# A change to a kernel

A Trainium2 kernel in Tile. Each change is traced through the code before it is run; then its result is given, and at the end why.

## The inputs

From the reference program:

~~~python
D_MODEL = 1024
BATCH = 1
SEQ = 2048
DEPTH = 1
HEAD_DIM = 64
HEADS_PER_GROUP = 8
ATTN_GROUPS = ((128, 1), (512, 4), (2048, 16))
N_GROUPS = len(ATTN_GROUPS)
N_ATTN_HEADS = N_GROUPS * HEADS_PER_GROUP
ATTN_WIDTH = HEADS_PER_GROUP * HEAD_DIM
QKV_WIDTH = N_GROUPS * 3 * ATTN_WIDTH
BLOCK = 128
POOL_WINDOWS = (2, 4, 8, 16)
POOL_GROUPS = len(POOL_WINDOWS)
POOL_WIDTH = D_MODEL // 2
PGW = POOL_WIDTH // POOL_GROUPS
NUM_BUCKETS = 32
MAX_DISTANCE = 2048
EPS = 1e-6
SPLIT_SIZES = (QKV_WIDTH, ATTN_WIDTH, POOL_WIDTH, POOL_WIDTH, D_MODEL, D_MODEL)
SPLIT_POINTS = (QKV_WIDTH,
                QKV_WIDTH + ATTN_WIDTH,
                QKV_WIDTH + ATTN_WIDTH + POOL_WIDTH,
                QKV_WIDTH + ATTN_WIDTH + 2 * POOL_WIDTH,
                QKV_WIDTH + ATTN_WIDTH + 2 * POOL_WIDTH + D_MODEL)
IN_WIDTH = QKV_WIDTH + ATTN_WIDTH + 2 * POOL_WIDTH + 2 * D_MODEL
kernel_name = "hybrid_dilated_attn_pool_gated_block"
def setup_inputs(seed: int = 0) -> dict:
    key = jax.random.key(seed)
    ks = jax.random.split(key, 14)
    f32 = jnp.float32
    nrm = lambda k, shape, s: (jax.random.normal(k, shape, f32) * s).astype(f32)
    return {
        "x": nrm(ks[0], (BATCH, SEQ, D_MODEL), 1.0),
        "c": nrm(ks[1], (BATCH, D_MODEL), 1.0),
        "norm_g": 1.0 + nrm(ks[2], (DEPTH, D_MODEL), 0.05),
        "w_ada": nrm(ks[3], (DEPTH, D_MODEL, 3 * D_MODEL), 0.5 * D_MODEL ** -0.5),
        "b_ada": nrm(ks[4], (DEPTH, 3 * D_MODEL), 0.01),
        "w_in": nrm(ks[5], (DEPTH, D_MODEL, IN_WIDTH), D_MODEL ** -0.5),
        "pool_w": nrm(ks[6], (DEPTH, POOL_GROUPS, PGW, PGW), PGW ** -0.5),
        "pool_scale": 1.0 + nrm(ks[7], (DEPTH, POOL_WIDTH), 0.1),
        "w_attn_br": nrm(ks[8], (DEPTH, ATTN_WIDTH, D_MODEL), ATTN_WIDTH ** -0.5),
        "w_pool_br": nrm(ks[9], (DEPTH, POOL_WIDTH, D_MODEL), POOL_WIDTH ** -0.5),
        "w_out": nrm(ks[10], (DEPTH, D_MODEL, D_MODEL), D_MODEL ** -0.5),
        "rel_bias": nrm(ks[11], (NUM_BUCKETS, N_ATTN_HEADS), 0.5),
        "final_g": 1.0 + nrm(ks[12], (D_MODEL,), 0.05),
    }
def setup_inputs(seed=0):
    import zlib
    import numpy as np
    out = dict(_drawn_inputs(seed))
    spreads = {}
    factors = {'norm_g': 3.259, 'b_ada': 8.0}
    for name, (base, spread) in spreads.items():
        noise = np.random.default_rng([zlib.crc32(name.encode()), seed]).standard_normal(out[name].shape)
        drawn = base * np.exp(spread * noise) if base else spread * noise
        out[name] = __import__('jax').numpy.asarray(drawn.astype(out[name].dtype))
    for name, factor in factors.items():
        out[name] = (out[name] * factor).astype(out[name].dtype)
    return out
~~~

## The kernel

This version passes the check below.

~~~python
from contextlib import ExitStack
from itertools import chain, islice
import numpy as np
import concourse.bass as bass
import concourse.tile as tile
from concourse import mybir
from concourse.masks import make_identity
from concourse._compat import with_exitstack
F32 = mybir.dt.float32
F32R = mybir.dt.float32r
AF = mybir.ActivationFunctionType
ALU = mybir.AluOpType
AX = mybir.AxisListType
PSUM = bass.MemoryType.PSUM
DRAM = bass.MemoryType.DRAM
P = 128
S = 2048
D = 1024
HALF = 1024
KC = D // P
NH = 8
EPS = 1e-6
NEG = -1e30
OFF_Z, OFF_U, OFF_ZP, OFF_GA, OFF_GP = 4608, 5120, 5632, 6144, 7168
WINS = (2, 4, 8, 16)
STEP = (1, 4, 8)
NHIST = (1, 4, 8)
GORDER = (1, 2, 0)
PAD = 16
FW = 383
RW = 132
NBIG = 34
def buckets():
    n = np.arange(S + 1)
    nf = np.maximum(n, 1).astype(np.float32)
    large = 16 + (np.log(nf / np.float32(16)) / np.float32(np.log(S / 16)) * np.float32(16)).astype(np.int32)
    return np.where(n < 16, n, np.minimum(large, 31))
def bucket_table():
    bucket = buckets()
    tab = np.zeros((33, 3, FW), np.float32)
    for g in range(3):
        for s in range(FW):
            e = 255 - s
            if 0 <= e <= (128, 128, 256)[g] and (g < 2 or e % 2 == 0):
                tab[bucket[e * STEP[g]], g, s] = 1.0
            else:
                tab[32, g, s] = NEG
    return tab
def prev_masks():
    k, q = np.arange(P)[:, None], np.arange(P)[None]
    return np.concatenate([k > q, (k + q) % 2 == 1], axis=1).astype(np.float32)
def stream():
    seq = []
    for hp in range(4):
        for g in GORDER:
            b = g * 1536 + hp * P
            seq += [("in", b + 512, "col"), ("in", b, "col"), ("in", b + 1024, "col")]
    seq += [("in", OFF_U + c * P, "col") for c in range(4)]
    seq += [("in", OFF_ZP + c * P, "col") for c in range(4)]
    for off, br in ((OFF_GP, "pbr"), (OFF_GA, "abr")):
        if br == "abr":
            seq += [("in", OFF_Z + c * P, "col") for c in range(4)]
        for u in range(4):
            seq += [("in", off + u * 256, "col"), (br, u * 256, "wide0"), ("in", off + u * 256 + P, "col")]
    seq += [("out", n * 256, k) for n in range(4) for k in ("wide0", "wide1")]
    return seq
def pack_weights(w):
    res = []
    for src, c0, kind in stream():
        a = w[src].reshape(-1, P, w[src].shape[1])
        if kind == "col":
            a = a[:, :, c0:c0 + P]
        else:
            k0 = 4 * int(kind[-1])
            a = a[k0:k0 + 4, :, c0:c0 + 256]
        res.append(a.transpose(1, 0, 2).reshape(P, 1024))
    return np.stack(res)
def tview(ap, g, t):
    if g == 0:
        return ap[:, t * P:(t + 1) * P]
    if g == 1:
        n, r = divmod(t, 4)
        return ap[:, 512 * n + r:512 * (n + 1):4]
    return ap[:, t::8]
def by_tile(ap, g):
    return ap if g == 0 else ap.rearrange("p (i r) -> p r i", r=STEP[g])
def kslot(g, t):
    if g == 1:
        n, r = divmod(t, 4)
        return r * 256 + n * P
    return t * P
def run(*gens):
    for g in gens:
        for _ in g:
            pass
def weave(main, n_main, side, n_side, skip=0):
    done = 0
    for i, _ in enumerate(main):
        while i >= skip and done < (i + 1 - skip) * n_side // (n_main - skip):
            done += 1
            next(side, None)
def mixed(main, side):
    for _ in main:
        next(side, None)
        yield
@with_exitstack
def block_kernel(ctx: ExitStack, tc: tile.TileContext, x, cols, b_gate, w_ada, wpk, pool_w, rel_bias, final_g, onehot,
                 cntw, prevs, out):
    nc = tc.nc
    const = ctx.enter_context(tc.tile_pool(name="const", bufs=1))
    big = ctx.enter_context(tc.tile_pool(name="big", bufs=NBIG))
    wp = ctx.enter_context(tc.tile_pool(name="wp", bufs=1))
    att = ctx.enter_context(tc.tile_pool(name="att", bufs=2))
    sm = ctx.enter_context(tc.tile_pool(name="sm", bufs=4))
    dram = ctx.enter_context(tc.tile_pool(name="dram", bufs=1, space=DRAM))
    ps_mm = ctx.enter_context(tc.tile_pool(name="ps_mm", bufs=2, space=PSUM))
    ps_qk = ctx.enter_context(tc.tile_pool(name="ps_qk", bufs=2, space=PSUM))
    ps_t = ctx.enter_context(tc.tile_pool(name="ps_t", bufs=1, space=PSUM))
    ps_o = ctx.enter_context(tc.tile_pool(name="ps_o", bufs=1, space=PSUM))
    et = mybir.EngineType
    start = ExitStack()
    start.enter_context(tc.manual_schedule(engines={et.PE, et.SP, et.DVE, et.Activation, et.Pool}))
    cnt = [0]
    pending_stores = []
    freed = []
    def store(dst, src, wait=4):
        pending_stores.append([wait, dst, src])
    def tick(n=1):
        for p in pending_stores:
            p[0] -= n
        freed[:] = [i - 1 for i in freed]
        while freed and freed[0] <= 0:
            freed.pop(0)
            fetch_part()
        while pending_stores and pending_stores[0][0] <= 0:
            _, dst, src = pending_stores.pop(0)
            nc.sync.dma_start(out=dst, in_=src)
    def b4(dtype=F32, name="b", n=HALF):
        cnt[0] += 1
        return big.tile([P, n], dtype, name=f"{name}{cnt[0]}", tag="b")
    def mm():
        return ps_mm.tile([P, HALF], F32, name="mm", tag="mm")
    def tp():
        return ps_t.tile([P, 512], F32, name="tp", tag="tp")
    seq = stream()
    n_blocks = len(seq)
    first_out = n_blocks - 8
    order = (list(range(n_blocks)) + list(range(first_out, n_blocks))) * 2
    raws, parts, state = {}, {}, {"raw": 0, "part": 0, "used": 0}
    def fetch_raw():
        i = state["raw"]
        if i < len(order):
            t = wp.tile([P, HALF], F32, name="wraw", tag="wraw", bufs=2)
            nc.sync.dma_start(out=t, in_=wpk[order[i]])
            raws[i] = t
            state["raw"] += 1
    def fetch_part(copy=nc.vector.tensor_copy):
        i = state["part"]
        if i >= 2 * len(order):
            return
        b, q = divmod(i, 2)
        raw = raws[b][:, q * 512:(q + 1) * 512]
        hi = wp.tile([P, 512], F32R, name="whi", tag="whi", bufs=6)
        lo = wp.tile([P, 512], F32R, name="wlo", tag="wlo", bufs=6)
        copy(out=hi, in_=raw)
        nc.gpsimd.tensor_tensor(out=lo, in0=raw, in1=hi.bitcast(F32), op=ALU.subtract)
        parts[i] = (hi, lo)
        state["part"] += 1
        if q == 1:
            del raws[b]
            fetch_raw()
    def take(kind):
        b = state["used"]
        state["used"] += 1
        assert seq[order[b]][2] == kind, (seq[order[b]], kind)
        n = P if kind == "col" else 256
        res = []
        for q in range(2):
            hi, lo = parts.pop(2 * b + q)
            res += [(hi[:, i:i + n], lo[:, i:i + n]) for i in range(0, 512, n)]
        return res
    def free():
        freed.append(2)
    def split(dst_hi, dst_lo, src, eng=nc.gpsimd):
        nc.scalar.copy(out=dst_hi, in_=src)
        eng.tensor_tensor(out=dst_lo, in0=src, in1=dst_hi.bitcast(F32), op=ALU.subtract)
    def mm3(ps, wparts, mparts, csl=slice(0, P), frees=True):
        nk = len(wparts)
        for k in range(nk):
            whi, wlo = wparts[k][0][:, csl], wparts[k][1][:, csl]
            mhi, mlo = mparts[k]
            for j, (w, m) in enumerate(((whi, mhi), (whi, mlo), (wlo, mhi))):
                for n in range(2):
                    nc.tensor.matmul(ps[:, n * 512:(n + 1) * 512], lhsT=w, rhs=m[:, n * 512:(n + 1) * 512],
                                     start=(k == 0 and j == 0), stop=(k == nk - 1 and j == 2))
            if frees and k in (nk // 2 - 1, nk - 1):
                free()
            tick()
            yield
    ident = const.tile([P, P], F32, name="ident")
    make_identity(nc, ident)
    ones = const.tile([P, P], F32, name="ones")
    nc.vector.memset(ones, 1.0)
    col = const.tile([P, 36], F32, name="col")
    nc.sync.dma_start(out=col, in_=cols)
    c_col, ng_col, bsh_col, bsc_col, psc_col = (col[:, a:b] for a, b in ((0, 8), (8, 16), (16, 24), (24, 32), (32, 36)))
    cw = const.tile([P, 4, 16], F32, name="cw")
    prevm = const.tile([P, 2, P], mybir.dt.bfloat16, name="prevm")
    mhalf = const.tile([P, 1], F32, name="mhalf")
    nc.vector.memset(mhalf, -0.5)
    def load_x(h, p, dst):
        nc.sync.dma_start(out=dst, in_=x[h * HALF + p * P:h * HALF + (p + 1) * P, :])
    def rstd(ssq, eng=nc.vector):
        ms = sm.tile([P, 1], F32, name="ms")
        eng.tensor_scalar(out=ms, in0=ssq, scalar1=1.0 / D, scalar2=EPS, op0=ALU.mult, op1=ALU.add)
        r = sm.tile([P, 1], F32, name="r")
        nc.gpsimd.tensor_tensor(out=r, in0=ms, in1=mhalf, op=ALU.pow)
        return r
    def new_x(h, p):
        xt = b4(name="x")
        load_x(h, p, xt)
        return xt
    def x_norm(xt):
        junk = att.tile([P, D], mybir.dt.bfloat16, name="junk", tag="l", bufs=3)
        ssq = sm.tile([P, 1], F32, name="ssq")
        nc.scalar.activation(out=junk, in_=xt, func=AF.Square, accum_out=ssq)
        r = rstd(ssq, nc.gpsimd)
        nc.vector.tensor_scalar(out=xt, in0=xt, scalar1=r, scalar2=None, op0=ALU.mult)
        return xt
    btab = dram.tile([3, NH, P, 256], F32, name="btab")
    fd = dram.tile([3, NH, FW], F32, name="fd")
    rb = const.tile([33, 24], F32, name="rb")
    nc.vector.memset(rb, 1.0)
    nc.sync.dma_start(out=rb[0:32, :], in_=rel_bias)
    oh = b4(name="oh")
    oh2 = b4(name="oh")
    nc.sync.dma_start(out=oh[0:33, :2 * FW], in_=onehot[:, :2 * FW])
    nc.sync.dma_start(out=oh2[0:33, :FW], in_=onehot[:, 2 * FW:])
    def offset_rows():
        for g in range(3):
            src = oh2[0:33, :FW] if g == 2 else oh[0:33, g * FW:(g + 1) * FW]
            ps = bank(g)
            nc.tensor.matmul(ps[0:NH, :FW], lhsT=rb[:, g * NH:(g + 1) * NH], rhs=src, start=True, stop=True)
            f = b4(name="fs")[:NH, :FW]
            nc.scalar.copy(out=f, in_=ps[0:NH, :FW])
            nc.sync.dma_start(out=fd[g], in_=f)
    def bias_tables():
        for g in GORDER:
            src = bass.AP(tensor=fd.tensor, offset=fd.offset + g * NH * FW + 127, ap=[[FW, NH], [-1, P], [1, 256]])
            nc.sync.dma_start(out=btab[g], in_=src)
    wav = w_ada.rearrange("(k p) n -> p k n", p=P)
    def bank(i):
        if i % 4 < 2:
            return ps_qk.tile([P, 512], F32, name="hp", tag="qk")
        return tp() if i % 4 == 2 else ps_o.tile([P, 512], F32, name="ops", tag="ops")
    def transposed_x(tiles, p0, hp_):
        n = len(tiles) * P
        for k in range(KC):
            ps = bank(k)
            for j, xt in enumerate(tiles):
                nc.tensor.transpose(ps[:, j * P:(j + 1) * P], xt[:, k * P:(k + 1) * P], ident)
            if len(hp_) == k:
                hp_.append((b4(F32R, "hhi"), b4(F32R, "hlo")))
            hi, lo = (t[:, p0 * P:p0 * P + n] for t in hp_[k])
            t = att.tile([P, 512], F32, name="hraw", tag="l", bufs=3)[:, :n]
            nc.scalar.activation(out=t, in_=ps[:, :n], func=AF.Identity, scale=gmul[:, k:k + 1],
                                 bias=shift_c[:, k:k + 1])
            nc.vector.tensor_copy(out=hi, in_=t)
            (nc.gpsimd if k % 2 else nc.vector).tensor_tensor(out=lo, in0=t, in1=hi.bitcast(F32), op=ALU.subtract)
            yield
    xT = [b4(name="xT") for _ in range(KC)]
    def raw_x(q, k):
        ps = bank(k)
        for j in range(4):
            nc.tensor.transpose(ps[:, j * P:(j + 1) * P], xs[4 * q + j][:, k * P:(k + 1) * P], ident)
        nc.scalar.copy(out=xT[k][:, q * 512:(q + 1) * 512], in_=ps)
    shift_c = const.tile([P, KC], F32, name="shift_c")
    scale_c = const.tile([P, KC], F32, name="scale_c")
    gmul = const.tile([P, KC], F32, name="gmul")
    hparts = []
    xs = [new_x(0, p) for p in range(8)]
    def ada_load(b):
        ts = []
        for q in range(4):
            t = b4(name="wada")
            for j in range(2):
                nc.sync.dma_start(out=t.rearrange("p (k j n) -> p k j n", j=2, n=256)[:, :, j, :],
                                  in_=wav[:, 2 * q:2 * q + 2, j * D + b * 256:j * D + b * 256 + 256])
            ts.append(t)
        return ts
    def ada_add(acc, t, k):
        if k == 0:
            nc.vector.tensor_scalar(out=acc, in0=t, scalar1=c_col[:, 0:1], scalar2=None, op0=ALU.mult)
        else:
            nc.vector.scalar_tensor_tensor(out=acc, in0=t, scalar=c_col[:, k:k + 1], in1=acc, op0=ALU.mult, op1=ALU.add)
    def ada_sum(ts, acc, ks):
        for k in ks:
            ada_add(acc, ts[k // 2][:, (k % 2) * 512:(k % 2) * 512 + 512], k)
    def ada_columns(b, acc):
        ps = bank(2 + b % 2)
        for i in range(4):
            nc.tensor.matmul(ps[:, i:i + 1], lhsT=acc[:, i * P:(i + 1) * P], rhs=ones[:, 0:1], start=(i == 0),
                             stop=(i == 3))
        bs = slice(2 * b, 2 * b + 2)
        nc.vector.tensor_tensor(out=scale_c[:, bs], in0=ps[:, 2:4], in1=bsc_col[:, bs], op=ALU.add)
        nc.vector.scalar_tensor_tensor(out=gmul[:, bs], in0=scale_c[:, bs], scalar=1.0, in1=ng_col[:, bs], op0=ALU.add,
                                       op1=ALU.mult)
        nc.vector.tensor_tensor(out=shift_c[:, bs], in0=ps[:, 0:2], in1=bsh_col[:, bs], op=ALU.add)
    def h_chunk(k, eng):
        t = xT[k]
        nc.scalar.activation(out=t, in_=t, func=AF.Identity, scale=gmul[:, k:k + 1], bias=shift_c[:, k:k + 1])
        hi, lo = b4(F32R, "hhi"), b4(F32R, "hlo")
        nc.scalar.copy(out=hi, in_=t)
        eng.tensor_tensor(out=lo, in0=t, in1=hi.bitcast(F32), op=ALU.subtract)
        hparts.append((hi, lo))
    def tile_constants():
        pm = b4(name="pm", n=2 * P)
        nc.sync.dma_start(out=pm, in_=prevs)
        nc.gpsimd.tensor_copy(out=prevm.rearrange("k m q -> k (m q)"), in_=pm)
    def next_h(hp_, tiles):
        for p in range(0, 8, 2):
            for i, _ in enumerate(transposed_x(tiles[p:p + 2], p, hp_)):
                if p and p < 6 and i in (3, 4):
                    x_norm(tiles[p + i - 1])
                yield
            if p < 4:
                tiles += [new_x(1, p + 4), new_x(1, p + 5)]
    kh = [[dram.tile([NHIST[g], P, 2, P], F32, name=f"kh{g}_{q}") for q in range(4)] for g in range(3)]
    vh = [[dram.tile([NHIST[g], P, P], F32, name=f"vh{g}_{q}") for q in range(4)] for g in range(3)]
    attn_d = [dram.tile([P, 4, HALF], F32, name=f"attn_d{h}") for h in range(2)]
    rows = [[dram.tile([HALF, 2, RW], F32, name=f"rows{h}_{q}") for q in range(4)] for h in range(2)]
    ucar = const.tile([P, 4, PAD], F32, name="ucar")
    gate_d = dram.tile([P, D], F32, name="gate_d")
    def first_unit(res):
        g = GORDER[0]
        blocks = [ada_load(0)]
        fetch_raw()
        fetch_raw()
        for b in range(1, 4):
            blocks.append(ada_load(b))
        accs = [b4(name="ada")[:, :512] for _ in range(4)]
        for p in range(6):
            x_norm(xs[p])
        for k in range(2):
            raw_x(0, k)
        x_norm(xs[6])
        ada_sum(blocks[0], accs[0], range(2))
        for k in range(2, 4):
            raw_x(0, k)
        x_norm(xs[7])
        for k in range(4, 8):
            raw_x(0, k)
        offset_rows()
        ada_sum(blocks[0], accs[0], range(2, 8))
        for k in range(8):
            raw_x(1, k)
        ada_columns(0, accs[0])
        for _ in range(6):
            fetch_part()
        ada_sum(blocks[1], accs[1], range(2))
        wts = [take("col") for _ in range(3)]
        kp, qp = mm(), mm()
        vp = [ps_qk.tile([P, 512], F32, name="vp", tag="qk") for _ in range(2)]
        dsts = [[kp[:, :512], kp[:, 512:]], [qp[:, :512], qp[:, 512:]], vp]
        def products(k, bs):
            hhi, hlo = hparts[k]
            for b in bs:
                whi, wlo = wts[b][k]
                for j, (w, m) in enumerate(((whi, hhi), (whi, hlo), (wlo, hhi))):
                    for n in range(2):
                        nc.tensor.matmul(dsts[b][n], lhsT=w, rhs=m[:, n * 512:(n + 1) * 512],
                                         start=(k == 0 and j == 0), stop=(k == KC - 1 and j == 2))
        for b in range(4):
            h_chunk(2 * b, nc.gpsimd if 0 < b < 3 else nc.vector)
            if b < 3:
                ada_sum(blocks[b + 1], accs[b + 1], range(4 if b else 2, 8))
            if b < 2:
                ada_sum(blocks[b + 2], accs[b + 2], range(4))
            h_chunk(2 * b + 1, nc.gpsimd if b < 3 else nc.vector)
            if 0 < b < 3:
                ada_columns(b + 1, accs[b + 1])
            products(2 * b, range(2))
            if b == 0:
                ada_columns(b + 1, accs[b + 1])
            products(2 * b, range(2, 3))
            tick()
            products(2 * b + 1, range(3))
            if b % 2:
                for _ in range(3):
                    free()
            tick()
        tick()
        bias_tables()
        nc.sync.dma_start(out=cw, in_=cntw)
        put_k(0, g, 0, kp, res)
        put_q(g, qp, res)
        vT = res["vT"] = b4(name="vT")
        for n in range(2):
            nc.scalar.copy(out=vT.rearrange("p (r n i) -> p n r i", r=4, n=2)[:, n],
                           in_=vp[n].rearrange("p (i r) -> p r i", r=4))
        load_bias(g, 0, res)
    def by_slot(t, g):
        return t if g == 0 else t.rearrange("p (r i) -> p r i", r=STEP[g])
    def put_k(h, g, hp, ps, res):
        nh = NHIST[g]
        khi, klo = b4(F32R, "khi"), b4(F32R, "klo")
        nc.scalar.copy(out=by_slot(khi, g), in_=by_tile(ps, g))
        nc.vector.tensor_tensor(out=by_slot(klo, g), in0=by_tile(ps, g), in1=by_slot(khi, g).bitcast(F32),
                                op=ALU.subtract)
        if h == 0:
            for i, t in enumerate((khi, klo)):
                if g == 1:
                    src = t.rearrange("p (r n i) -> p r n i", r=4, n=2)[:, :, 1, :]
                else:
                    src = t[:, HALF - nh * P:].rearrange("p (t i) -> p t i", i=P)
                store(kh[g][hp][:, :, i, :].rearrange("t p i -> p t i"), src.bitcast(F32))
        res["k"] = khi, klo
    def put_q(g, ps, res):
        qhi, qlo = b4(F32R, "qhi"), b4(F32R, "qlo")
        nc.scalar.activation(out=by_slot(qhi, g), in_=by_tile(ps, g), func=AF.Copy, scale=0.125)
        nc.vector.scalar_tensor_tensor(out=by_slot(qlo, g), in0=by_tile(ps, g), scalar=0.125,
                                       in1=by_slot(qhi, g).bitcast(F32), op0=ALU.mult, op1=ALU.subtract)
        res["q"] = qhi, qlo
    def load_bias(g, hp, res):
        bt = res["bias"] = att.tile([P, 2, 256], F32, name="bias", tag="bias", bufs=2)
        nc.sync.dma_start(out=bt, in_=btab[g, 2 * hp:2 * hp + 2].rearrange("h q k -> q h k"))
    def unit(h, g, hp, hparts, res):
        ps = mm()
        yield from mm3(ps, take("col"), hparts)
        put_k(h, g, hp, ps, res)
        ps = mm()
        yield from mm3(ps, take("col"), hparts)
        put_q(g, ps, res)
        load_bias(g, hp, res)
        ps = mm()
        yield from mm3(ps, take("col"), hparts)
        vT = res["vT"] = b4(name="vT")
        nc.scalar.copy(out=by_slot(vT, g), in_=by_tile(ps, g))
    def attention(h, g, hp, res):
        ks, qs = res["k"], res["q"]
        v = b4(name="v")
        vcur = [v[:, t * P:(t + 1) * P] for t in range(8)]
        bt = res["bias"]
        edge = lambda t: g == 2 or (g == 1 and t < 4) or (g == 0 and t == 0)
        st = [{} for _ in range(8)]
        if g == 0:
            attnT = b4(name="attnT")
        def prefetch(t):
            if t >= 8:
                return
            d = st[t]
            d["prev"] = None
            if h == 1 and edge(t):
                ht = {0: 0, 1: t % 4, 2: t}[g]
                d["kh"] = att.tile([P, 2, 256], F32R, name="khist", tag="khist", bufs=3)
                nc.sync.dma_start(out=d["kh"][:, :, 0:P].bitcast(F32), in_=kh[g][hp][ht])
                k0 = kslot(g, t)
                for i in range(2):
                    nc.sync.dma_start(out=d["kh"][:, i, P:256].bitcast(F32), in_=ks[i][:, k0:k0 + P].bitcast(F32))
                d["prev"] = att.tile([P, P], F32, name="vhist", tag="vhist", bufs=4)
                nc.sync.dma_start(out=d["prev"], in_=vh[g][hp][ht])
            elif not edge(t):
                d["prev"] = vcur[t - (1, 4)[g]]
        def flip(q):
            ps = tp()
            for t in range(4 * q, 4 * q + 4):
                k0 = kslot(g, t)
                nc.tensor.transpose(ps[:, (t % 4) * P:(t % 4) * P + P], res["vT"][:, k0:k0 + P], ident)
            nc.scalar.copy(out=v[:, q * 512:(q + 1) * 512], in_=ps)
            for t in range(4 * q, 4 * q + 4) if h == 0 else ():
                i = t - 8 + NHIST[g]
                if i >= 0 and g < 2:
                    store(vh[g][hp][i], vcur[t])
                elif i >= 0:
                    for j in range(2):
                        store(vh[g][hp][i][1 - j::2], vcur[t][j::2])
        def logits(t):
            d = st[t]
            if g == 0:
                d["row3"] = sm.tile([P, 3, RW], F32, name="row3", tag="row3", bufs=5)
                nc.sync.dma_start(out=d["row3"][:, 0:2, :], in_=rows[h][hp][t * P:(t + 1) * P])
                d["rw"] = d["row3"][:, 2, :]
            else:
                d["rw"] = sm.tile([P, RW], F32, name="row", tag="row", bufs=5)
            nk = d["nk"] = P if h == 0 and edge(t) else 256
            l = d["l"] = att.tile([P, 2, 256], F32, name="l", tag="l", bufs=3)
            rw = d["rw"]
            k0 = kslot(g, t)
            if nk == P:
                keys = [k[:, k0:k0 + P] for k in ks]
            elif not edge(t):
                keys = [k[:, k0 - P:k0 + P] for k in ks]
            else:
                keys = [d["kh"][:, i, :] for i in range(2)]
            qt = [q[:, k0:k0 + P] for q in qs]
            qks = [ps_qk.tile([P, 512], F32, name="qk", tag="qk") for _ in range(2)]
            for j, (qi, ki) in enumerate(((0, 0), (1, 0), (0, 1))):
                for i in range(2):
                    a = slice(64 * i, 64 * i + 64)
                    nc.tensor.matmul(qks[i][:, :nk], lhsT=qt[qi][a], rhs=keys[ki][a], start=(j == 0), stop=(j == 2))
            nm = rw[:, 128:130]
            for i in range(2):
                nc.vector.tensor_tensor_reduce(out=l[:, i, :nk], in0=qks[i][:, :nk], in1=bt[:, i, 256 - nk:],
                                               scale=-1.0, scalar=1e38, op0=ALU.add, op1=ALU.min,
                                               accum_out=nm[:, i:i + 1])
            for i in range(2):
                nc.scalar.activation(out=l[:, i, :nk], in_=l[:, i, :nk], func=AF.Exp, scale=-1.0,
                                     bias=nm[:, i:i + 1], accum_out=rw[:, 130 + i:131 + i])
            if nk == 256:
                prev, cur = l[:, :, 0:P], l[:, :, P:256]
                if g < 2:
                    d["far"] = sm.tile([P, 2], F32, name="far")
                    junk = att.tile([P, P], mybir.dt.bfloat16, name="dot", tag="dot", bufs=1)
                    nc.vector.tensor_tensor(out=cur, in0=cur, in1=prev, op=ALU.add)
                    for i in range(2):
                        nc.vector.tensor_tensor_reduce(out=junk, in0=prev[:, i, :], in1=ident, scale=1.0, scalar=0.0,
                                                       op0=ALU.mult, op1=ALU.add, accum_out=d["far"][:, i:i + 1])
                else:
                    for i in range(2):
                        nc.vector.tensor_tensor(out=cur[:, :, i::2], in0=cur[:, :, i::2], in1=prev[:, :, 1 - i::2],
                                                op=ALU.add)
        def transposed(t):
            d = st[t]
            nk = d["nk"]
            pps = tp()[:, :256].rearrange("p (i q) -> p i q", i=2)
            for i in range(2):
                nc.tensor.transpose(pps[:, i, :], d["l"][:, i, nk - P:nk], ident)
            pT = d["pT"] = att.tile([P, 2, 2, P], F32, name="pT", tag="pT", bufs=2)
            nc.scalar.copy(out=pT[:, 1], in_=pps)
            if nk == 256:
                m = prevm[:, g // 2, :].unsqueeze(1).broadcast_to([P, 2, P])
                nc.gpsimd.tensor_tensor(out=pT[:, 0], in0=pT[:, 1], in1=m, op=ALU.mult)
                nc.gpsimd.tensor_tensor(out=pT[:, 1], in0=pT[:, 1], in1=pT[:, 0], op=ALU.subtract)
                if g < 2:
                    vd = d["vd"] = att.tile([P, P], F32, name="vd", tag="vd", bufs=2)
                    nc.gpsimd.tensor_tensor(out=vd, in0=d["prev"], in1=vcur[t], op=ALU.subtract)
        def output(t):
            d = st[t]
            ops = ps_o.tile([P, 512], F32, name="ops", tag="ops")
            full = d["nk"] == 256
            vs = [(1, vcur[t])] + ([(0, d["prev"])] if full else [])
            for i in range(2):
                hs = slice(i * 64, (i + 1) * 64)
                for b, vv in vs:
                    nc.tensor.matmul(ops[:, hs], lhsT=d["pT"][:, b, i, :], rhs=vv[:, hs], start=(b == 1),
                                     stop=(b == 0 or not full))
            rw = d["rw"]
            if full and g < 2:
                for i in range(2):
                    hs = slice(i * 64, (i + 1) * 64)
                    nc.vector.scalar_tensor_tensor(out=rw[:, hs], in0=d["vd"][:, hs], scalar=d["far"][:, i:i + 1],
                                                   in1=ops[:, hs], op0=ALU.mult, op1=ALU.add)
            else:
                nc.vector.tensor_copy(out=rw[:, 0:P], in_=ops[:, :P])
            if g:
                dst = rows[h][hp][:, g - 1, :]
                if g == 1:
                    n, r = divmod(t, 4)
                    dst = dst[512 * n + r:512 * (n + 1):4, :]
                else:
                    dst = dst[t::8, :]
                store(dst, rw, 2)
                return
            row = d["row3"]
            nm, den = row[:, :, 128:130], row[:, :, 130:132]
            mn = sm.tile([P, 1, 2], F32, name="mn")
            nc.vector.tensor_reduce(out=mn.rearrange("p o h -> p (o h)"), in_=nm.rearrange("p g h -> p h g"),
                                    axis=AX.X, op=ALU.min)
            e = sm.tile([P, 3, 2], F32, name="e")
            nc.vector.tensor_tensor(out=e, in0=mn.broadcast_to([P, 3, 2]), in1=nm, op=ALU.subtract)
            nc.scalar.activation(out=e, in_=e, func=AF.Exp)
            wd = sm.tile([P, 3, 2], F32, name="wd")
            nc.vector.tensor_tensor(out=wd, in0=e, in1=den, op=ALU.mult)
            sd = sm.tile([P, 1, 2], F32, name="sd")
            nc.vector.tensor_reduce(out=sd.rearrange("p o h -> p (o h)"), in_=wd.rearrange("p g h -> p h g"),
                                    axis=AX.X, op=ALU.add)
            nc.vector.reciprocal(out=sd, in_=sd)
            nc.vector.tensor_tensor(out=e, in0=e, in1=sd.broadcast_to([P, 3, 2]), op=ALU.mult)
            ov = row[:, :, 0:P].rearrange("p g (h c) -> p g h c", c=64)
            nc.vector.tensor_tensor(out=ov, in0=ov, in1=e.unsqueeze(3).broadcast_to([P, 3, 2, 64]), op=ALU.mult)
            nc.vector.tensor_tensor(out=row[:, 0, 0:P], in0=row[:, 0, 0:P], in1=row[:, 1, 0:P], op=ALU.add)
            nc.vector.tensor_tensor(out=row[:, 0, 0:P], in0=row[:, 0, 0:P], in1=row[:, 2, 0:P], op=ALU.add)
        def joined(t):
            aps = tp() if t < 7 else ps_o.tile([P, 512], F32, name="ops", tag="ops")
            nc.tensor.transpose(aps[:, :P], st[t]["row3"][:, 0, 0:P], ident)
            nc.scalar.copy(out=attnT[:, t * P:(t + 1) * P], in_=aps[:, :P])
        prefetch(0)
        prefetch(1)
        yield
        for s in range(12):
            if s < 8:
                prefetch(s + 2)
                logits(s)
                yield
            if s < 2:
                flip(s)
                yield
            if 1 <= s < 9:
                transposed(s - 1)
                yield
            if 2 <= s < 10:
                output(s - 2)
                yield
            if g == 0 and 4 <= s:
                joined(s - 4)
                yield
        if g == 0:
            store(attn_d[h][:, hp, :], attnT)
    def sigmoid(ps):
        s = b4(name="sg")
        nc.scalar.activation(out=s, in_=ps, func=AF.Sigmoid)
        return s
    def msplit(m, eng=nc.gpsimd):
        hi, lo = b4(F32R, "mhi"), b4(F32R, "mlo")
        nc.scalar.copy(out=hi, in_=m)
        eng.tensor_tensor(out=lo, in0=m, in1=hi.bitcast(F32), op=ALU.subtract)
        return [(hi[:, j * 512:(j + 1) * 512], lo[:, j * 512:(j + 1) * 512]) for j in range(2)]
    def branch(hparts, gated, merged, mparts=None):
        add = bool(merged)
        if not add:
            merged += [[], []]
        for u in range(4):
            if not add:
                for q in range(2):
                    merged[q].append(b4(name="mg"))
            for j in range(2):
                ps = mm()
                yield from mm3(ps, take("col"), hparts)
                sg = sigmoid(ps)
                if j == 0:
                    wb = take("wide0")
                elif u == 3 and add:
                    for i in range(3):
                        mparts += msplit(merged[0][i])
                ps = mm()
                yield from mm3(ps, wb, gated, slice(j * P, (j + 1) * P), frees=(j == 1))
                msl = slice(j * 512, j * 512 + 512)
                for q in range(2):
                    psl = slice(q * 512, q * 512 + 512)
                    if not add:
                        nc.vector.tensor_tensor(out=merged[q][u][:, msl], in0=ps[:, psl], in1=sg[:, psl], op=ALU.mult)
                    else:
                        nc.vector.tensor_tensor(out=sg[:, psl], in0=ps[:, psl], in1=sg[:, psl], op=ALU.mult)
                        m = merged[q][u][:, msl]
                        (nc.vector if u == 3 else nc.gpsimd).tensor_tensor(out=m, in0=m, in1=sg[:, psl], op=ALU.add)
        if add:
            mparts += msplit(merged[0][3])
    def pool_in(h, hparts, pooled, todo):
        for gi in range(4):
            ps = mm()
            for _ in mm3(ps, take("col"), hparts):
                next(todo[0], None) if todo else None
                yield
            cur = b4(name="u0")
            nc.scalar.copy(out=cur, in_=ps)
            todo[:] = [chain(*todo, pool_sums(h, gi, cur, pooled))]
    def pool_sums(h, gi, u0, pooled):
        pad = ucar[:, gi, :]
        if h == 0:
            pad = sm.tile([P, PAD], F32, name="pad", tag="pad")
            nc.vector.memset(pad, 0.0)
            nc.vector.tensor_copy(out=ucar[:, gi, :], in_=u0[:, HALF - PAD:])
        cur = u0
        d = 1
        while d < WINS[gi]:
            nxt = b4(name="us")
            nc.vector.tensor_tensor(out=nxt[:, d:], in0=cur[:, d:], in1=cur[:, :HALF - d], op=ALU.add)
            nc.vector.tensor_tensor(out=nxt[:, :d], in0=cur[:, :d], in1=pad[:, PAD - d:], op=ALU.add)
            if 2 * d < WINS[gi]:
                npad = sm.tile([P, PAD], F32, name="pad", tag="pad")
                nc.vector.tensor_tensor(out=npad[:, 2 * d - 1:], in0=pad[:, 2 * d - 1:], in1=pad[:, d - 1:PAD - d],
                                        op=ALU.add)
                pad = npad
            cur = nxt
            d *= 2
            yield
        if h == 0:
            nc.vector.tensor_tensor(out=cur[:, :PAD], in0=cur[:, :PAD], in1=cw[:, gi, :], op=ALU.mult)
        nc.vector.scalar_tensor_tensor(out=cur, in0=cur, scalar=1.0 / WINS[gi], in1=u0, op0=ALU.mult, op1=ALU.subtract)
        yield
        phi, plo = b4(F32R, "phi"), b4(F32R, "plo")
        split(phi, plo, cur)
        pooled.append((phi, plo))
        yield
    def pool_weights():
        pw = b4(name="pw", n=512)
        nc.sync.dma_start(out=pw.rearrange("c (g e) -> c g e", e=P), in_=pool_w.rearrange("g c e -> c g e"))
        pwh = b4(F32R, "pwh", 512)
        pwl = b4(F32R, "pwl", 512)
        split(pwh, pwl, pw)
        return pwh, pwl
    def pool_out(hparts, pooled, gated, pwh, pwl, todo):
        for gi in range(4):
            ps = mm()
            for _ in mm3(ps, take("col"), hparts):
                next(todo[0], None)
                yield
            assert len(pooled) > gi
            sg = sigmoid(ps)
            nc.vector.tensor_tensor(out=sg, in0=ps, in1=sg, op=ALU.mult)
            phi, plo = pooled[gi]
            gsl = slice(gi * P, (gi + 1) * P)
            for q in range(2):
                sl = slice(q * 512, (q + 1) * 512)
                ps = bank(q)
                for i, (w, m) in enumerate(((pwh, phi), (pwh, plo), (pwl, phi))):
                    nc.tensor.matmul(ps, lhsT=w[:, gsl], rhs=m[:, sl], start=(i == 0), stop=(i == 2))
                nc.vector.scalar_tensor_tensor(out=sg[:, sl], in0=ps, scalar=psc_col[:, gi:gi + 1], in1=sg[:, sl],
                                               op0=ALU.mult, op1=ALU.mult)
            ghi, glo = b4(F32R, "gphi"), b4(F32R, "gplo")
            split(ghi, glo, sg)
            gated.append((ghi, glo))
    def attn_gate(h, hparts, gated):
        for c in range(4):
            ps = mm()
            yield from mm3(ps, take("col"), hparts)
            sg = sigmoid(ps)
            nc.vector.tensor_tensor(out=sg, in0=ps, in1=sg, op=ALU.mult)
            at = b4(name="at")
            nc.sync.dma_start(out=at, in_=attn_d[h][:, c, :])
            nc.gpsimd.tensor_tensor(out=at, in0=at, in1=sg, op=ALU.mult)
            ghi, glo = b4(F32R, "gahi"), b4(F32R, "galo")
            split(ghi, glo, at)
            gated.append((ghi, glo))
    def gate_rows():
        bg = b4(name="bg")
        nc.sync.dma_start(out=bg, in_=b_gate.partition_broadcast(P))
        acc = b4(name="ada")
        ts = []
        for k in range(KC + 2):
            if k < KC:
                ts.append(b4(name="wada"))
                nc.sync.dma_start(out=ts[k], in_=wav[:, k, 2 * D:])
            if k >= 2:
                ada_add(acc, ts[k - 2], k - 2)
            yield
        for _ in range(4):
            yield
        for n in range(2):
            sl = slice(n * 512, (n + 1) * 512)
            ps = tp()
            nc.tensor.matmul(ps, lhsT=ones, rhs=acc[:, sl], start=True, stop=True)
            nc.vector.tensor_tensor(out=bg[:, sl], in0=ps, in1=bg[:, sl], op=ALU.add)
            yield
        nc.sync.dma_start(out=gate_d, in_=bg)
    def out_half(h, q, mparts, rows_bc):
        gate_bc, fg_bc = rows_bc
        lag = 2 - h * q
        ys, ssqs = [], []
        for p in range(4):
            y = b4(name="y")
            load_x(h, 4 * q + p, y)
            ys.append(y)
            ssqs.append(sm.tile([P, 4], F32, name="ssq4"))
        def finish(n, p, t):
            y = ys[p][:, n * 256:(n + 1) * 256]
            (nc.gpsimd if n < 2 else nc.vector).tensor_tensor(out=y, in0=y, in1=t, op=ALU.add)
            nc.scalar.activation(out=t, in_=y, func=AF.Square, accum_out=ssqs[p][:, n:n + 1])
        def normed(p):
            y = ys[p]
            ssq = sm.tile([P, 1], F32, name="ssq")
            nc.vector.tensor_reduce(out=ssq, in_=ssqs[p], axis=AX.X, op=ALU.add)
            r = rstd(ssq, nc.gpsimd)
            yo = b4(name="yo")
            nc.vector.tensor_tensor(out=yo, in0=y, in1=fg_bc, op=ALU.mult)
            nc.scalar.activation(out=yo, in_=yo, func=AF.Copy, scale=r)
            t0 = h * HALF + (4 * q + p) * P
            store(out[t0:t0 + P, :], yo, 2)
        for n in range(4):
            wo = take("wide0") + take("wide1")
            pst = mm()
            def product(k, p, fresh, last, pos):
                mhi, mlo = (t[:, p * P:(p + 1) * P] for t in mparts[k])
                for i, (st, mv) in enumerate(((mhi, wo[k][0]), (mhi, wo[k][1]), (mlo, wo[k][0]))):
                    nc.tensor.matmul(pst[:, pos:pos + 256], lhsT=st, rhs=mv, start=(fresh and i == 0),
                                     stop=(last and i == 2))
            if n < 3:
                for k in range(KC):
                    for p in range(4):
                        product(k, p, k == 0 and p % 2 == 0, k == KC - 1 and p % 2 == 1, p * 256)
                    if k % 2:
                        free()
                    tick()
                    yield
                t = b4(name="yt").rearrange("p (t c) -> p t c", c=256)
                gn = gate_bc[:, n * 256:(n + 1) * 256].unsqueeze(1).broadcast_to([P, 4, 256])
                nc.vector.tensor_tensor(out=t, in0=pst.rearrange("p (t c) -> p t c", c=256), in1=gn, op=ALU.mult)
                for p in range(4):
                    finish(n, p, t[:, p, :])
            else:
                for p in range(4):
                    if p:
                        pst = mm()
                    for k in range(KC):
                        product(k, p, k == 0, k == KC - 1, 0)
                        if p == 3 and k % 2:
                            free()
                        if k % 4 == 3:
                            tick()
                            yield
                    t = att.tile([P, 256], F32, name="yt", tag="pT", bufs=2)
                    nc.vector.tensor_tensor(out=t, in0=pst[:, :256], in1=gate_bc[:, n * 256:],
                                            op=ALU.mult)
                    finish(n, p, t)
                    if p >= lag:
                        normed(p - lag)
                for p in range(4 - lag, 4):
                    normed(p)
    for h in range(2):
        queue, n_queue = iter(()), 0
        gates = gate_rows() if h == 0 else iter(())
        for hp in range(4):
            for g in GORDER:
                res = {}
                if not (h or hp) and g == GORDER[0]:
                    first_unit(res)
                    start.close()
                    ctx.enter_context(tc.manual_schedule(engines={et.PE, et.SP}))
                    tile_constants()
                else:
                    main = unit(h, g, hp, hparts, res)
                    weave(mixed(main, gates) if hp or g == GORDER[-1] else main, 24, queue, n_queue, 1)
                    run(queue)
                queue = attention(h, g, hp, res)
                n_queue = 28 if g else 36
        pooled, merged, gated = [], [], []
        pwh, pwl = pool_weights()
        todo = []
        weave(pool_in(h, hparts, pooled, todo), 32, queue, n_queue)
        run(queue)
        run(pool_out(hparts, pooled, gated, pwh, pwl, todo))
        run(branch(hparts, gated, merged))
        gated = []
        run(attn_gate(h, hparts, gated))
        m0 = []
        run(branch(hparts, gated, merged, m0))
        rows_bc = b4(name="gate"), b4(name="fg")
        nc.sync.dma_start(out=rows_bc[0], in_=gate_d)
        nc.sync.dma_start(out=rows_bc[1], in_=final_g.partition_broadcast(P))
        mparts = []
        xs1, hparts = [], [] if h == 0 else hparts
        def ahead():
            for i in range(4):
                if h == 0:
                    xs1.append(new_x(1, i))
                yield
            for i in range(4):
                mparts.extend(msplit(merged[1][i], nc.vector))
                yield
                if h == 0:
                    x_norm(xs1[i])
                yield
        side = ahead()
        weave(out_half(h, 0, m0, rows_bc), 32, side, 12, 2)
        run(side)
        if h == 0:
            side = next_h(hparts, xs1)
            weave(out_half(h, 1, mparts, rows_bc), 32, side, 32, 1)
            run(side)
        else:
            run(out_half(h, 1, mparts, rows_bc))
    tick(100)
_OUT_SHAPE = (S, D)
def kernel(**inputs):
    import concourse.bacc as _bacc
    import concourse.tile as _tile
    from concourse import mybir as _mybir
    from concourse.bass_utils import run_bass_kernel_spmd as _run
    v = {k: np.asarray(a) for k, a in inputs.items()}
    chunks = lambda a: a.reshape(-1, P).T
    b_ada = v["b_ada"][0]
    cols = np.concatenate([chunks(v["c"][0]), chunks(v["norm_g"][0]), chunks(b_ada[:D]), chunks(b_ada[D:2 * D]),
                           chunks(v["pool_scale"][0])], axis=1)
    cntw = np.stack([np.float32(w) / np.minimum(np.arange(1, PAD + 1), w).astype(np.float32) for w in WINS])
    wpk = pack_weights({"in": v["w_in"][0], "abr": v["w_attn_br"][0], "pbr": v["w_pool_br"][0], "out": v["w_out"][0]})
    arrs = {
        "x": v["x"][0], "cols": cols, "b_gate": b_ada[2 * D:], "w_ada": v["w_ada"][0], "wpk": wpk,
        "pool_w": v["pool_w"][0], "rel_bias": v["rel_bias"], "final_g": v["final_g"],
        "onehot": bucket_table().reshape(33, 3 * FW),
        "cntw": np.ascontiguousarray(np.broadcast_to(cntw, (P, 4, PAD))),
        "prevs": prev_masks(),
    }
    nc = _bacc.Bacc("TRN2", target_bir_lowering=False, num_devices=1)
    arrays, args = {}, []
    for name, a in arrs.items():
        a = np.ascontiguousarray(a)
        arrays[f"in_{name}_dram"] = a
        args.append(nc.dram_tensor(f"in_{name}_dram", a.shape, _mybir.dt.from_np(a.dtype), kind="ExternalInput").ap())
    args.append(nc.dram_tensor("out_0_dram", _OUT_SHAPE, F32, kind="ExternalOutput").ap())
    with _tile.TileContext(nc) as tc:
        block_kernel(tc, *args)
    r = _run(nc, [arrays], core_ids=[0])
    return r.results[0]["out_0_dram"].reshape(1, S, D)
~~~

## The check

Each version is built for the chip and then run in the instruction-level simulator with its race detector on. The run must end, and the outputs must be finite and agree with the reference within bounds. A version can fail by a data race, a semaphore race, a deadlock, NaN or inf, wrong values, a read of memory that it has not written, or a refusal by the build. The simulator fills memory that was never written with NaN and refuses most reads of bytes that still belong to an earlier tile. Tile gives a tile its slot at its first write; tiles of one tag take their slots in the order in which the code first writes them, while other ready work may be reordered; a deadlock over slots is found when the kernel is built.

## Change 1, to the kernel above

~~~diff
--- before.py
+++ after.py
@@ -150,12 +150,13 @@
     def fetch_raw():
         i = state["raw"]
         if i < len(order):
-            t = wp.tile([P, HALF], F32, name="wraw", tag="wraw", bufs=2)
+            t = wp.tile([P, HALF], F32, name="wraw", tag="wraw", bufs=3)
             nc.sync.dma_start(out=t, in_=wpk[order[i]])
             raws[i] = t
             state["raw"] += 1
-    def fetch_part(copy=nc.vector.tensor_copy):
-        i = state["part"]
+    def fetch_part(i=None, copy=nc.vector.tensor_copy):
+        if i is None:
+            i = state["part"]
         if i >= 2 * len(order):
             return
         b, q = divmod(i, 2)
@@ -165,7 +166,7 @@
         copy(out=hi, in_=raw)
         nc.gpsimd.tensor_tensor(out=lo, in0=raw, in1=hi.bitcast(F32), op=ALU.subtract)
         parts[i] = (hi, lo)
-        state["part"] += 1
+        state["part"] = max(state["part"], i + 1)
         if q == 1:
             del raws[b]
             fetch_raw()
@@ -174,11 +175,10 @@
         state["used"] += 1
         assert seq[order[b]][2] == kind, (seq[order[b]], kind)
         n = P if kind == "col" else 256
-        res = []
-        for q in range(2):
-            hi, lo = parts.pop(2 * b + q)
-            res += [(hi[:, i:i + n], lo[:, i:i + n]) for i in range(0, 512, n)]
-        return res
+        return halves(2 * b, n) + halves(2 * b + 1, n)
+    def halves(i, n):
+        hi, lo = parts.pop(i)
+        return [(hi[:, j:j + n], lo[:, j:j + n]) for j in range(0, 512, n)]
     def free():
         freed.append(2)
     def split(dst_hi, dst_lo, src, eng=nc.gpsimd):
@@ -244,8 +244,8 @@
             f = b4(name="fs")[:NH, :FW]
             nc.scalar.copy(out=f, in_=ps[0:NH, :FW])
             nc.sync.dma_start(out=fd[g], in_=f)
-    def bias_tables():
-        for g in GORDER:
+    def bias_tables(gs):
+        for g in gs:
             src = bass.AP(tensor=fd.tensor, offset=fd.offset + g * NH * FW + 127, ap=[[FW, NH], [-1, P], [1, 256]])
             nc.sync.dma_start(out=btab[g], in_=src)
     wav = w_ada.rearrange("(k p) n -> p k n", p=P)
@@ -301,6 +301,8 @@
         for i in range(4):
             nc.tensor.matmul(ps[:, i:i + 1], lhsT=acc[:, i * P:(i + 1) * P], rhs=ones[:, 0:1], start=(i == 0),
                              stop=(i == 3))
+        return ps
+    def ada_scale(b, ps):
         bs = slice(2 * b, 2 * b + 2)
         nc.vector.tensor_tensor(out=scale_c[:, bs], in0=ps[:, 2:4], in1=bsc_col[:, bs], op=ALU.add)
         nc.vector.scalar_tensor_tensor(out=gmul[:, bs], in0=scale_c[:, bs], scalar=1.0, in1=ng_col[:, bs], op0=ALU.add,
@@ -334,8 +336,8 @@
     def first_unit(res):
         g = GORDER[0]
         blocks = [ada_load(0)]
-        fetch_raw()
-        fetch_raw()
+        for _ in range(3):
+            fetch_raw()
         for b in range(1, 4):
             blocks.append(ada_load(b))
         accs = [b4(name="ada")[:, :512] for _ in range(4)]
@@ -354,35 +356,38 @@
         ada_sum(blocks[0], accs[0], range(2, 8))
         for k in range(8):
             raw_x(1, k)
-        ada_columns(0, accs[0])
-        for _ in range(6):
-            fetch_part()
-        ada_sum(blocks[1], accs[1], range(2))
-        wts = [take("col") for _ in range(3)]
+        ps = ada_columns(0, accs[0])
+        for i in (0, 2, 4):
+            fetch_part(i)
+        ada_scale(0, ps)
+        bias_tables(GORDER[:1])
+        load_bias(g, 0, res)
+        wts = [halves(i, P) for i in (0, 2, 4)]
+        state["used"] += 3
         kp, qp = mm(), mm()
         vp = [ps_qk.tile([P, 512], F32, name="vp", tag="qk") for _ in range(2)]
         dsts = [[kp[:, :512], kp[:, 512:]], [qp[:, :512], qp[:, 512:]], vp]
-        def products(k, bs):
+        def products(k, js):
             hhi, hlo = hparts[k]
-            for b in bs:
-                whi, wlo = wts[b][k]
-                for j, (w, m) in enumerate(((whi, hhi), (whi, hlo), (wlo, hhi))):
+            for j in js:
+                for b in range(3):
+                    w, m = (wts[b][k][j == 1], hlo if j == 2 else hhi)
                     for n in range(2):
                         nc.tensor.matmul(dsts[b][n], lhsT=w, rhs=m[:, n * 512:(n + 1) * 512],
                                          start=(k == 0 and j == 0), stop=(k == KC - 1 and j == 2))
         for b in range(4):
-            h_chunk(2 * b, nc.gpsimd if 0 < b < 3 else nc.vector)
+            h_chunk(2 * b, nc.vector if b == 0 else nc.gpsimd)
+            if b == 0:
+                for i in (1, 3, 5):
+                    fetch_part(i, nc.scalar.copy)
+                for w, q in zip(wts, (1, 3, 5)):
+                    w += halves(q, P)
+            h_chunk(2 * b + 1, nc.gpsimd if b < 3 else nc.vector)
             if b < 3:
-                ada_sum(blocks[b + 1], accs[b + 1], range(4 if b else 2, 8))
-            if b < 2:
-                ada_sum(blocks[b + 2], accs[b + 2], range(4))
-            h_chunk(2 * b + 1, nc.gpsimd if b < 3 else nc.vector)
-            if 0 < b < 3:
-                ada_columns(b + 1, accs[b + 1])
-            products(2 * b, range(2))
-            if b == 0:
-                ada_columns(b + 1, accs[b + 1])
-            products(2 * b, range(2, 3))
+                ada_sum(blocks[b + 1], accs[b + 1], range(8))
+            products(2 * b, range(3))
+            if b < 3:
+                ada_scale(b + 1, ada_columns(b + 1, accs[b + 1]))
             tick()
             products(2 * b + 1, range(3))
             if b % 2:
@@ -390,7 +395,7 @@
                     free()
             tick()
         tick()
-        bias_tables()
+        bias_tables(GORDER[1:])
         nc.sync.dma_start(out=cw, in_=cntw)
         put_k(0, g, 0, kp, res)
         put_q(g, qp, res)
@@ -398,7 +403,6 @@
         for n in range(2):
             nc.scalar.copy(out=vT.rearrange("p (r n i) -> p n r i", r=4, n=2)[:, n],
                            in_=vp[n].rearrange("p (i r) -> p r i", r=4))
-        load_bias(g, 0, res)
     def by_slot(t, g):
         return t if g == 0 else t.rearrange("p (r i) -> p r i", r=STEP[g])
     def put_k(h, g, hp, ps, res):
~~~

### Trace

1. The diff in order.
 - `fetch_raw`: tag "wraw" goes from `bufs=2` to `bufs=3`, each slot `[P, HALF]` F32.
 - `fetch_part(i=None, copy=...)`: explicit index, and `state["part"] = max(state["part"], i + 1)`.
 - `take` now goes through `halves(i, n)`.
 - `bias_tables(gs)` takes a group list.
 - `ada_columns` returns its PSUM tile, and `ada_scale` does the adds.
 - `first_unit`: three `fetch_raw` calls; parts 0, 2, 4 on VectorE and then 1, 3, 5 through `nc.scalar.copy`; earlier group-1 bias DMAs; reordered `products`; whole `ada_sum` per block; `free` and `tick` kept.
 - End of `first_unit`: `bias_tables(GORDER[1:])`, and the late `load_bias` removed.

2. Indices of the parts. `fetch_part(0)`, `(2)`, `(4)` give b = 0, 1, 2 and q = 0. The raws 0, 1, 2 exist after three fetches. state["part"] becomes 1, 3, 5. Then `fetch_part(1)`, `(3)`, `(5)` have q = 1, so each deletes its raw and fetches raws 3, 4, 5. state["part"] is 5, 5, 6. The next unnamed call takes part 6 from raws[3], which is present. Nothing is skipped or fetched twice.

3. Does `wts` hold the right chunks? `halves(0, P)` gives four pairs, k = 0..3, and `w += halves(1, P)` extends the same list object in place with k = 4..7. `products(0, ...)` touches k = 0 and runs after the extension anyway. `state["used"] += 3` matches the three former `take` calls, so the next `take` pops parts 6 and 7. Closed.

4. Are the three products still hi·hi, lo·hi and hi·lo? `wts[b][k][j == 1]` with `m = hlo if j == 2 else hhi`: j = 0 is whi·hhi, j = 1 is wlo·hhi, j = 2 is whi·hlo. That is the same set. The first matmul on each destination is k = 0, j = 0 with start, and the last is k = 7, j = 2 with stop. Each destination is one 512-column bank: kp has two, qp two, vp two. The Trainium skill's PSUM page says a start clears bits over its own 2 KiB bank only, so interleaving the six groups does no harm.

5. PSUM total: ps_mm 2 × 2 banks, ps_qk 2, ps_t 1, ps_o 1, in all 8. `ada_columns(b)` uses `bank(2 + b % 2)`, which is tp or ops, never the vp banks. `ada_scale` reads the returned tile before another tile of that tag is written. Unchanged in size.

6. Are gmul and shift_c written before `h_chunk` reads them? `ada_scale(0)` covers columns 0 and 1, read by chunks 0 and 1. Trip b = 0 does `ada_sum(blocks[1])` over range(8), then columns and scale 1 for chunks 2 and 3. Trip b = 2 does scale 3 for chunks 6 and 7. Trip 3 needs none. Every accumulator begins with k = 0, the initialising form.

7. Can the in-order queues lock? VectorE: parts 0, 2, 4, then scale 0 waiting for PE's `ada_columns(0)`, whose accumulator is done earlier. ScalarE: activation and copy of chunk 0, then the copies of parts 1, 3, 5, which need raw DMAs and the other three of six whi slots. GpSimd: the six lo subtractions, with chunk 1 after them. PE: products(0) needs chunk 0 and the quarters, then `ada_columns(1)` needs accumulator 1, which VectorE makes without any PE result from products. SP: `fetch_raw` of raw 3 waits for raw 0's two readers, all issued earlier. No ring.

8. Refills. `free()` three times at b = 1 appends [2, 2, 2]; the closing tick makes them 1, and the first tick in b = 2 fetches parts 6, 7, 8. Their slots come from parts 0, 2, 4, whose last use is k = 3, already issued on PE. No deadlock.

9. Bias tables. fd is written by `offset_rows` before `bias_tables(GORDER[:1])`; the AP for group 1 spans rows of 383 with in-row offsets 0 to 382, inside the row. `load_bias` reads btab[1] after its write, on tracked DRAM tiles. Groups 2 and 0 are written at the end, before units read them.

10. Does the third wraw slot fit? Growth is 4096 bytes per partition, so the space is added up. Bytes per partition, each tile rounded to 32.
 - const: ident 512, ones 512, col 160, cw 256, prevm 512, mhalf 32, rb 96, three small columns 96, ucar 256: 2432.
 - big: 34 × 4096 = 139264.
 - wp: 3 × 4096 + 6 × 2048 + 6 × 2048 = 36864.
 - att: l 3 × 2048 = 6144, bias 4096, khist 3 × 2048 = 6144, vhist 2048, dot 256, pT 4096, vd 1024: 23808.
 - sm: row3 5 × 1600 = 8000, row 5 × 544 = 2720, pad 256, nine small names (ms, r, ssq, far, mn, e, wd, sd, ssq4) at 4 × 32 = 1152: 12128.
 Sum: 2432 + 139264 + 36864 + 23808 + 12128 = 214496.

11. The limit. The Trainium skill's SBUF page gives 224 KiB active less 16 KiB of descriptor scratch: 229376 − 16384 = 212992. The sum is 1504 bytes over. Could rounding explain the excess? Removing all the padding saves 16 + 28 in const, 160 in the rows and 752 in the small sm tiles, 956 in all, giving 213540, still 548 over. The earlier version is 214496 − 4096 = 210400, which fits with 2592 bytes left, consistent with its passing. All these pools are entered on the same `ctx` and stay open together, and no slot count elsewhere is lowered.

12. Weighing. The indices, product terms, ordering and PSUM hold. The SBUF reservation exceeds the partition on every schedule, and it is met at the build, before anything runs. The remaining doubt is that the page writes the usable size as approximate. The forecast is a refusal for lack of space.

Verdict before the run: the build refuses it (chance of passing: 7 in 100).

### Result

The version was refused by the build.

~~~text
ValueError: Not enough space for pool "sm" with 11.84375 kb per partition, max_allocated=0 in MemoryType.SB. There was 10.21875 kb per partition left
  Pool allocated at kernel.py:114
  line 895, in kernel: block_kernel(tc, *args)
~~~

## Trying a fix

Steps 10 and 11 found this. The message's 11.84375 kb is their 12128 bytes for "sm"; 10.21875 kb left is 10464, so 1664 bytes are missing, not 1504. The setter is "wraw" at `bufs=3`. Its purpose stays; `row3` and `pad` can give 1728 bytes.

~~~diff
--- before.py
+++ after.py
@@ -482,5 +482,5 @@
             d = st[t]
             if g == 0:
-                d["row3"] = sm.tile([P, 3, RW], F32, name="row3", tag="row3", bufs=5)
+                d["row3"] = sm.tile([P, 3, RW], F32, name="row3", tag="row3", bufs=4)
                 nc.sync.dma_start(out=d["row3"][:, 0:2, :], in_=rows[h][hp][t * P:(t + 1) * P])
                 d["rw"] = d["row3"][:, 2, :]
@@ -593,4 +593,7 @@
         yield
         for s in range(12):
+            if g == 0 and 4 <= s:
+                joined(s - 4)
+                yield
             if s < 8:
                 prefetch(s + 2)
@@ -605,7 +608,4 @@
             if 2 <= s < 10:
                 output(s - 2)
-                yield
-            if g == 0 and 4 <= s:
-                joined(s - 4)
                 yield
         if g == 0:
@@ -662,5 +662,5 @@
         pad = ucar[:, gi, :]
         if h == 0:
-            pad = sm.tile([P, PAD], F32, name="pad", tag="pad")
+            pad = sm.tile([P, PAD], F32, name="pad", tag="pad", bufs=2)
             nc.vector.memset(pad, 0.0)
             nc.vector.tensor_copy(out=ucar[:, gi, :], in_=u0[:, HALF - PAD:])
@@ -672,5 +672,5 @@
             nc.vector.tensor_tensor(out=nxt[:, :d], in0=cur[:, :d], in1=pad[:, PAD - d:], op=ALU.add)
             if 2 * d < WINS[gi]:
-                npad = sm.tile([P, PAD], F32, name="pad", tag="pad")
+                npad = sm.tile([P, PAD], F32, name="pad", tag="pad", bufs=2)
                 nc.vector.tensor_tensor(out=npad[:, 2 * d - 1:], in0=pad[:, 2 * d - 1:], in1=pad[:, d - 1:PAD - d],
                                         op=ALU.add)
~~~

"sm" falls by 1600 + 128 to 10400 bytes, 64 below what is left. With `joined(s - 4)` ahead of `logits(s)`, four `row3` slots cover tiles s - 3 to s, and `output(s - 4)` is two steps old. At most two pads live at once. The new risk is `attnT` taking its "b" slot slightly earlier, or a fault of the reordered `first_unit` that the refusal hid. Both look small. Chance of passing: 84 in 100.

The patched version passed the check.

The run confirms that the reservation now fits and that the reordered `first_unit` passes in the simulator; the patched version was not run on a chip. The patch cures the fault and keeps the third raw slot. It gives up the fifth `row3` slot, so a tile's row load waits for `joined(s - 4)`, and two spare `pad` slots. No run tested either hunk alone. `khist` at `bufs=2` would free 2048 bytes by itself.

## Why change 1 failed

A pool must fit in what is left of the partition once the pools before it have their slots, whichever of them grew. The rule comes from the message; the Trainium skill's SBUF page gives the scale, 224 KiB less 16 KiB of scratch. "sm" itself did not grow. What protected it before the change was the smaller "wp": its request then left 2432 bytes.

On a chip. The build refuses this version, so no program exists and nothing reaches a chip.

The trace in hindsight. The forecast was right. Steps 10 and 11 decided it, and step 10's total for "sm" equals the message's figure exactly, which bears out its rounding. Step 11 is false in "1504 bytes over": the message gives 12128 − 10464 = 1664. So is its "2592 bytes left" for the earlier version: 4096 − 1664 = 2432. Its "still 548 over" rests on the same limit and is 160 too low, so it should be 708. The 160 bytes between are explained by no printed line; the limit of 212992 was taken from an approximate figure. Step 7's "raw 0's two readers" is false: each of parts 0 and 1 has a copy and a GpSimd subtract reading it, four reads. The refused version never ran, so it tested none of the ordering claims; the patched version, which keeps that order in `first_unit`, ran and passed.

To carry over. When a change adds a buffer to a tag in a kernel whose SBUF is nearly full, multiply the tile's bytes by the added slots and add up every pool open at once, because the refusal may name a later pool that did not change. Keep a margin for a small discrepancy, since the usable size on the skill page is approximate.
